# A change to a kernel

A Trainium2 kernel in raw Bass. Each change is traced through the code before it is run; then its result is given, and at the end why.

## The inputs

From the reference program:

~~~python
D_MODEL = 1024
BATCH = 1
SEQ = 256
DEPTH = 1
HEAD_DIM = 64
SWA_Q_HEADS = 8
SWA_KV_HEADS = 2
SWA_GROUP = SWA_Q_HEADS // SWA_KV_HEADS
WINDOW = 128
FOX_HEADS = 4
MLA_HEADS = 4
MLA_Q_RANK = 256
MLA_KV_RANK = 128
MLA_NOPE_DIM = 64
MLA_ROPE_DIM = 32
MLA_V_DIM = 64
ROPE_THETA = 10000.0
REL_BUCKETS = 32
REL_MAX_DIST = 128
D_FF = 2816
CONV_WIDTH = 3
Q_BLOCK = 128
EPS = 1e-6
NEG_INF = -1e30
SWA_WIDTH = SWA_Q_HEADS * HEAD_DIM
FOX_WIDTH = FOX_HEADS * HEAD_DIM
MLA_WIDTH = MLA_HEADS * MLA_V_DIM
MIX_WIDTH = SWA_WIDTH + FOX_WIDTH + MLA_WIDTH
SWA_COLS = (SWA_Q_HEADS + 2 * SWA_KV_HEADS) * HEAD_DIM
FOX_COLS = 3 * FOX_HEADS * HEAD_DIM + FOX_HEADS
MLA_COLS = MLA_Q_RANK + MLA_KV_RANK + MLA_ROPE_DIM
IN_COLS = SWA_COLS + FOX_COLS + MLA_COLS
MLA_QK_DIM = MLA_NOPE_DIM + MLA_ROPE_DIM
GLA_HEADS = 4
GLA_DK = 64
GLA_DV = 128
GLA_KEY_W = GLA_HEADS * GLA_DK
GLA_VAL_W = GLA_HEADS * GLA_DV
GLA_GATE_RANK = 16
GLA_GATE_NORMALIZER = 16.0
GLA_CHUNK = 64
def setup_inputs(seed=0):
    out = dict(first_inputs(seed))
    for name, value in second_inputs(seed + 1).items():
        if name != "x":
            out[name + "_2"] = value
    return out
def setup_inputs(seed=0):
    import zlib
    import numpy as np
    out = dict(_drawn_inputs(seed))
    spreads = {}
    factors = {'swa_sinks': 3.383,
     'b_alpha_2': 4.084,
     'gla_norm_g_2': 3.243,
     'pool_scale_2': 3.422,
     'b_router_group_2': 17.685,
     'b_router_expert_2': 27.131,
     'norm2_g_2': 2.881}
    for name, (base, spread) in spreads.items():
        noise = np.random.default_rng([zlib.crc32(name.encode()), seed]).standard_normal(out[name].shape)
        drawn = base * np.exp(spread * noise) if base else spread * noise
        out[name] = __import__('jax').numpy.asarray(drawn.astype(out[name].dtype))
    for name, factor in factors.items():
        out[name] = (out[name] * factor).astype(out[name].dtype)
    return out
~~~

## The kernel

This version passes the check below. Parts that the changes do not touch are left out, as marked.

~~~python
import math
from contextlib import ExitStack
import numpy as np
import concourse.bass as bass
from concourse import mybir
from concourse.alu_op_type import AluOpType as ALU
P = 128
S = 256
TT = S // P
D = 1024
KD = D // P
HD = 64
SWA_HEADS, SWA_KV, FOX_HEADS, MLA_HEADS = 8, 2, 4, 4
HEADS = SWA_HEADS + FOX_HEADS + MLA_HEADS
WINDOW = 128
NOPE, ROPE = 64, 32
HALF = ROPE // 2
MLA_QK = NOPE + ROPE
Q_RANK, KV_RANK = 256, 128
BUCKETS, MAX_DIST = 32, 128
D_FF = 2816
FF_CHUNK = 256
FF_CHUNKS = D_FF // FF_CHUNK
FF_TILES = D_FF // P
EPS = 1e-6
NEG = -1e30
GLA_HEADS, GLA_DK, GLA_DV, GLA_RANK, GLA_CHUNK = 4, 64, 128, 16, 64
GLA_KEY, GLA_VAL = GLA_HEADS * GLA_DK, GLA_HEADS * GLA_DV
GATE_NORMALIZER = 16.0
POOL_WINDOWS = (2, 4, 8, 16)
POOL_G = len(POOL_WINDOWS)
PAD = max(POOL_WINDOWS)
GROUPS, PER_GROUP = 4, 8
EXPERTS = GROUPS * PER_GROUP
TOP_K = 2
SLOTS = S * TOP_K
SB = SLOTS // P
CH = 64
MORE = S // CH - 1
TASKS = SLOTS // CH
D_EXP = 256
NORM_PARTS = (2, 4, 6, 2, 2, 2, 2, 8, 2, 1, 1)
RING = 6
UNIT = 2048
U_PROJ = 0
U_WOUT = U_PROJ + 8
U_FFN = U_WOUT + 4
U_GLA = U_FFN + 3 * FF_CHUNKS
U_BRANCH = U_GLA + 16
U_WOUT2 = U_BRANCH + 4
U_EXP = U_WOUT2 + 4
UNITS = U_EXP + 3 * EXPERTS
class Columns:
    def __init__(self):
        self.at, self.size = {}, 0
    def add(self, name, n):
        self.at[name] = (self.size, self.size + n)
        self.size += n
    def __getitem__(self, name):
        a, b = self.at[name]
        return slice(a, b)
CC = Columns()
# ... lines 63 to 68 left out
VC = Columns()
# ... lines 70 to 73 left out
RC = Columns()
# ... lines 75 to 77 left out
SC = Columns()
# ... lines 79 to 82 left out
def parts_before(event):
    return sum(NORM_PARTS[:event])
def roots_of(event):
    return 2 if NORM_PARTS[event] == 2 else 1
def roots_before(event):
    return sum(roots_of(e) for e in range(event))
class Chain:
    def __init__(self, engine, sem):
        self.engine, self.sem, self.n, self.extra = engine, sem, 0, 0
    def mark(self, instruction):
        instruction.then_inc(self.sem, 1)
        self.n += 1
    def sync(self):
        self.engine.wait_ge(self.sem, self.n + self.extra)
    def __call__(self, instruction):
        self.mark(instruction)
        self.sync()
def build(nc, x_in, units_in, const_in, vec_in, rows_in, small_in, out):
    fp32, i32, f32r = mybir.dt.float32, mybir.dt.int32, mybir.dt.float32r
    ACT = mybir.ActivationFunctionType
    AX = mybir.AxisListType
    MUL, ADD, SUB, MAX, MIN, EQ, GT = ALU.mult, ALU.add, ALU.subtract, ALU.max, ALU.min, ALU.is_equal, ALU.is_gt
    ds = bass.ds
    mm = nc.tensor.matmul
    line_dram = nc.dram_tensor("line_scratch", [SWA_HEADS, P, P + S], fp32, kind="Internal").ap()
    ctx = ExitStack()
    with ctx:
        def sb(name, shape, dt=fp32):
            return ctx.enter_context(nc.sbuf_tensor(name, shape, dt))
        def sem(name):
            return ctx.enter_context(nc.semaphore(name))
# ... lines 114 to 116 left out
        with nc.sbuf_tensor("rows", [P, RC.size], fp32) as rows:
# ... lines 118 to 122 left out
        X = sb("X", [P, TT, D])
        with nc.sbuf_tensor("HN", [P, TT, D], fp32) as HN:
            pass
        third_high = sb("third_high", [P, UNIT], f32r)
        with nc.sbuf_tensor("HT", [P, KD, S], fp32) as HT:
            pass
        XW = sb("xw", [P, 2, KD, 2 * CH], f32r)
# ... lines 130 to 134 left out
        ARENA = 22600
# ... lines 136 to 139 left out
        psum = ctx.enter_context(nc.psum_tensor("psum", [P, 8, 512], fp32))
        with nc.sbuf_tensor("arena", [P, ARENA], fp32) as arena:
            pass
        with ExitStack() as space:
            def parts_tensor(name, shape):
                return [space.enter_context(nc.sbuf_tensor(f"{name}_{part}", [P, *shape], f32r))
                        for part in ("high", "low")]
            space.enter_context(nc.sbuf_tensor("ffn_float32", [P, FFN_FLOAT32], fp32))
            HTH, HTL = parts_tensor("ht", (KD, S))
            AFH, AFL = parts_tensor("af", (2, 2, S))
            FWH, FWL = parts_tensor("ffn_w", (2, UNIT))
        with ExitStack() as space:
            space.enter_context(nc.sbuf_tensor("experts_float32", [P, EXPERTS_FLOAT32], fp32))
            YH = space.enter_context(nc.sbuf_tensor("weighted", [P, 2, D], f32r))
            W = space.enter_context(nc.sbuf_tensor("token_onehot", [P, 2, S], f32r))
            EWH, EWL = parts_tensor("expert_w", (2, UNIT))
        class Arena:
            def __init__(self):
                self.at = 0
            def tile(self, *dims):
                n = math.prod(dims)
                v = arena[:, self.at:self.at + n]
                self.at += n
                assert self.at <= ARENA, self.at
                if len(dims) == 1:
                    return v
                names = "abcd"[:len(dims)]
                return v.rearrange(f"p ({' '.join(names)}) -> p {' '.join(names)}",
                                   **{k: d for k, d in zip(names[1:], dims[1:])})
        def c_(name):
            return const[:, CC[name]]
        def v_(name, i):
            a = VC[name].start + i
            return vec[:, a:a + 1]
        def r_(name):
            return rows[:, RC[name]]
        def s_(name):
            return small[:, SC[name]]
        ident, ones, tri, stri, btri = c_("ident"), c_("ones"), c_("tri"), c_("stri"), c_("btri")
        causal, iota = c_("causal"), c_("iota")
        A = Arena()
        bias = A.tile(SWA_HEADS, P + S)
        line = A.tile(P + S)
        QA, KA, VA = A.tile(4, S), A.tile(S), A.tile(TT, P)
        QF, KF, VF = A.tile(2, S), A.tile(2, S), A.tile(TT, 256)
        CQ, CK = A.tile(TT, Q_RANK), A.tile(TT, 164)
        CQT, CKT = A.tile(2, S), A.tile(S)
        QM, KM = A.tile(TT, MLA_HEADS, MLA_QK), A.tile(TT, MLA_HEADS, MLA_QK)
        VM = A.tile(TT, MLA_HEADS, HD)
        QMT, KMT = A.tile(MLA_HEADS, S), A.tile(MLA_HEADS, S)
        QR = A.tile(TT, MLA_HEADS + 1, ROPE)
        rot = A.tile(4, TT, (MLA_HEADS + 1) * HALF)
        FT = A.tile(S)
        fz, fabs, fexp, flog, flf = (A.tile(TT, FOX_HEADS) for _ in range(5))
        NS = 3
        SM = A.tile(NS, P + S + 2)
        PT = A.tile(2, 3, P)
        O = A.tile(TT, D)
        nmax, psums, rsum = A.tile(HEADS, 2), A.tile(HEADS, 2), A.tile(HEADS, 2)
        A = Arena()
        U = A.tile(2, 4, S)
        G = A.tile(2, 2, S)
        AF = A.tile(2, 2, S)
        T2 = A.tile(TT, D)
        assert A.at <= FFN_FLOAT32
        A = Arena()
        AL = A.tile(S)
        SP = arena[:, A.at:A.at + KD * S].rearrange("p (a b) -> p a b", a=KD)
        z2, zabs, zexp, LA = A.tile(TT, GLA_KEY), A.tile(TT, GLA_KEY), A.tile(TT, GLA_KEY), A.tile(TT, GLA_KEY)
        BC, EB, ENB, KE = A.tile(2, S), A.tile(2, S), A.tile(2, S), A.tile(2, S)
        DEC = A.tile(2, 4)
        QD, KDE, KEND = A.tile(2, S), A.tile(2, S), A.tile(2, S)
        QZ = A.tile(2, TT, 2, P)
        KET, V = A.tile(TT, GLA_KEY), A.tile(TT, GLA_VAL)
        ST = A.tile(TT, GLA_HEADS, P)
        SS = A.tile(3, 2, S)
        OHN, OT = A.tile(TT, GLA_VAL), A.tile(4, S)
        UP, PA, PB = A.tile(POOL_G, PAD + S), A.tile(POOL_G, PAD + S), A.tile(POOL_G, PAD + S)
        PM, YP, RS = A.tile(POOL_G, S), A.tile(POOL_G, S), A.tile(4, S)
        SG = A.tile(KD, S)
        T1a, T1b = A.tile(2, S), A.tile(2, S)
        A = Arena()
        NR = GROUPS + EXPERTS
        LG = A.tile(TT, NR)
        EM, EQX, CAND, OH1, OH2, M, RK, PR = (A.tile(TT, EXPERTS) for _ in range(8))
        g4a, g4b, g4c, g4d = (A.tile(TT, GROUPS) for _ in range(4))
        col = A.tile(16, TT)
        CNT, CUM, START = A.tile(EXPERTS), A.tile(EXPERTS), A.tile(EXPERTS)
        NJ = EXPERTS * MORE
        MF, MC, MS, MB, onesrow = (A.tile(NJ) for _ in range(5))
        TASK, total_f = A.tile(5, TASKS), A.tile(1)
        PG = A.tile(TT, SLOTS)
        TOH = PG.rearrange("p a b -> p (a b)")[:, 0:TASKS * NJ].rearrange("p (a b) -> p a b", a=TASKS)
        TMUL = A.tile(TASKS, NJ)
        XS = A.tile(KD, SLOTS + CH)
        RN, RH, RW = A.tile(TT, EXPERTS), A.tile(TT, TOP_K, P), A.tile(TT, TOP_K, 2 * EXPERTS)
        TW = A.tile((MORE + 1) * 2 * EXPERTS)
        TS, UG = A.tile(2 * D_EXP), A.tile(2 * D_EXP)
        SL, AT = A.tile(D_EXP), A.tile(D_EXP)
        AE, XWT = A.tile(2, P), A.tile(KD, CH)
# ... lines 240 to 251 left out
        lat_hn, lat_tr, lat_ct, lat_up, q_split, qk_rot, qk_tr, qmt_sb, kmt_sb = map(
            sem, ("lat_hn", "lat_tr", "lat_ct", "lat_up", "q_split", "qk_rot", "qk_tr", "qmt_sb", "kmt_sb"))
        fz_ready, flog_ready, flf_ready, ft_done, ft_sb = map(
            sem, ("fz_ready", "flog_ready", "flf_ready", "ft_done", "ft_sb"))
        s_done, s_read, mx_ready, exp_done, pt_done, pt_sb, pv_done, o_sb = map(
            sem, ("s_done", "s_read", "mx_ready", "exp_done", "pt_done", "pt_sb", "pv_done", "o_sb"))
        hi_ready, lo_ready, ht_hi, ht_lo, af_parts = map(sem, ("hi_ready", "lo_ready", "ht_hi", "ht_lo", "af_parts"))
        tap_last, gate_conv, gelu_done, act_ready = map(
            sem, ("tap_last", "gate_conv", "gelu_done", "act_ready"))
        al_done, al_sb, z_done, z_abs, z_log, la_ready, bc_done, exps_done = map(
            sem, ("al_done", "al_sb", "z_done", "z_abs", "z_log", "la_ready", "bc_done", "exps_done"))
        g_dve, g_act, kend_tr, kend_sb, v_sb, st_done, st_sb, inc_done, states_ready, o_done, ohn_ready = map(
            sem, ("g_dve", "g_act", "kend_tr", "kend_sb", "v_sb", "st_done", "st_sb", "inc_done",
                  "states_ready", "o_done", "ohn_ready"))
        ot_tr, ot_sb, pool_in, pool_sums, pm_ready, pool_done, yp_sb, merged = map(
            sem, ("ot_tr", "ot_sb", "pool_in", "pool_sums", "pm_ready", "pool_done", "yp_sb", "merged"))
        lg_done, top_in, top_exp, top_e, top_eexp, m_ready, rank_done, pg_ready = map(
            sem, ("lg_done", "top_in", "top_exp", "top_e", "top_eexp", "m_ready", "rank_done", "pg_ready"))
        total_ready, tasks_ready = sem("total_ready"), sem("tasks_ready")
        xs_done, xs_dve, xs_act = map(sem, ("xs_done", "xs_dve", "xs_act"))
        table_in, table_done, table_sb = map(sem, ("table_in", "table_done", "table_sb"))
        pad_zero, starts_ready, xw_hi, xw_lo, low_half, up_summed, silu_done, at_ready, at_tr, ae_ready = map(
            sem, ("pad_zero", "starts_ready", "xw_hi", "xw_lo", "low_half", "up_summed", "silu_done", "at_ready",
                  "at_tr", "ae_ready"))
        y_hi, y_lo, scattered = map(sem, ("y_hi", "y_lo", "scattered"))
        more_loaded, more_xw, more_up, more_silu, more_at, more_tr, more_ae, more_hi, more_lo, more_scattered = map(
            sem, ("more_loaded", "more_xw", "more_up", "more_silu", "more_at", "more_tr", "more_ae", "more_hi",
                  "more_lo", "more_scattered"))
        more_in, more_table, more_table_sb, more_added = map(
            sem, ("more_in", "more_table", "more_table_sb", "more_added"))
        out_ready, out_stored, final_x = sem("out_ready"), sem("out_stored"), sem("final_x")
        up_conv, pool_zero = sem("up_conv"), sem("pool_zero")
        dve_steps, act_steps, pool_steps = sem("dve_steps"), sem("act_steps"), sem("pool_steps")
        block = ctx.enter_context(nc.Block())
        def unit(engine, n, i=0):
            engine.wait_ge(unit_loaded[n % RING], 16 * (n // RING + 1) + 16 * i)
            return ring[:, n % RING, :]
        def splits(n):
            if n < U_GLA:
                return n - U_FFN + 1
            k = n - U_EXP
            return 3 * FF_CHUNKS + k + 1 - max(k - 1, 0) // 3
        def splits_per_turn(n):
            return RING if n < U_GLA else 4
        def gate_of(e):
            return U_EXP if e == 0 else U_EXP - 1 + 3 * e
        def down_of(e):
            return UNITS - 1 if e == EXPERTS - 1 else U_EXP + 4 + 3 * e
        def parts_slot(n):
            if n < U_GLA:
                return FWH[:, n % 2, :], FWL[:, n % 2, :]
            if n != U_EXP and (n - U_EXP) % 3 != 2:
                return EWH[:, 1, :], EWL[:, 1, :]
            e = (n - U_EXP + 1) // 3
            return (EWH[:, 0, :], EWL[:, 0, :]) if e % 2 == 0 else (third_high[:, :], third_low[:, :])
        def slot_free_at(n):
            if n < U_GLA:
                return n - 1 if n >= U_FFN + 2 else None
            if n != U_EXP and (n - U_EXP) % 3 != 2:
                e = (n - U_EXP) // 3
                return gate_of(e - 1) + 2 if e >= 1 else None
            e = (n - U_EXP + 1) // 3
            return gate_of(e - 2) + 1 if e >= 2 else None
        def split_hi(act, n, i=0):
            w = unit(act, n, i)
            if slot_free_at(n) is not None:
                act.wait_ge(unit_used, i * RING + slot_free_at(n))
            nc.scalar.activation(parts_slot(n)[0], w, ACT.Copy).then_inc(hi_ready, 1)
        def split_lo(dve, n, i=0):
            dve.wait_ge(hi_ready, i * splits_per_turn(n) + splits(n))
            h, l = parts_slot(n)
            nc.vector.tensor_tensor(l, ring[:, n % RING, :], h.bitcast(fp32), SUB).then_inc(lo_ready, 1)
        def proj_bank(i):
            return psum[:, i % 8, :].rearrange("p (a b) -> p a b", a=2)
# ... lines 326 to 363 left out
        def _(pe):
            busy_with = HT[:, :, :].rearrange("p a b -> p (a b)")
            def stay_busy(count, bank=0, data=busy_with):
                for _ in range(count):
                    mm(psum[:, bank, :], ident, data[:, 0:512], start=True, stop=True)
            def transposes(stage):
                pe.wait_ge(hn_dve, stage + 1)
                pe.wait_ge(hn_act, stage + 1)
                for b in range(KD // 2):
                    for k in range(2):
                        for tt in range(TT):
                            at = k * S + tt * P
                            last = nc.tensor.transpose(psum[:, b, at:at + P],
                                                       HN[:, tt, (2 * b + k) * P:(2 * b + k + 1) * P], ident)
                    last.then_inc(tr_done, 1)
            def ht_ready(stage):
                pe.wait_ge(ht_dve, stage + (stage < 2))
                pe.wait_ge(ht_act, stage + (stage < 2))
            def features(bank, w, half, stride=FF_CHUNK):
                for k in range(KD):
                    last = mm(psum[:, bank, half * S:half * S + S], w[:, k * stride + half * P:k * stride + half * P + P],
                              HT[:, k, :], start=k == 0, stop=k == KD - 1)
                return last
            def tokens(bank, w, a, n, at):
                for tt in range(TT):
                    for k in range(KD):
                        last = mm(psum[:, bank, tt * S + at:tt * S + at + n] if n != P else
                                  psum[:, bank, at + tt * P:at + tt * P + n],
                                  HT[:, k, tt * P:(tt + 1) * P], w[:, k * FF_CHUNK + a:k * FF_CHUNK + a + n],
                                  start=k == 0, stop=k == KD - 1)
                return last
            def rows_out(n0, count, lhs, ready=None):
                for j in range(count):
                    if ready is not None:
                        pe.wait_ge(ready, max(j + 1, 2))
                    w = unit(pe, n0 + j)
                    for kk in range(2):
                        for tt in range(TT):
                            for n in range(2):
                                last = mm(psum[:, 4 + 2 * tt + n, :], lhs[:, 2 * j + kk, tt * P:(tt + 1) * P],
                                          w[:, kk * D + n * 512:kk * D + n * 512 + 512],
                                          start=j == 0 and kk == 0, stop=j == count - 1 and kk == 1)
                    last.then_inc(unit_used, 1)
# ... lines 407 to 411 left out
            for i in range(8):
                if i == 3:
                    pe.wait_ge(const_loaded, 16)
                    pe.wait_ge(small_loaded, 16)
                    mm(psum[0:SWA_HEADS, 4, 0:P + S], s_("rel")[0:BUCKETS, :], c_("bucket")[0:BUCKETS, :],
                       start=True, stop=True).then_inc(line_done, 1)
                if i == 4:
                    pe.wait_ge(line_sb, 1)
# ... lines 420 to 445 left out
            mm(psum[0:FOX_HEADS, 6, 0:S], flf[:, 0, :], const[:, CC["tri"].start:CC["ones"].stop],
               start=True, stop=False)
            mm(psum[0:FOX_HEADS, 6, P:S], flf[:, 1, :], tri, start=False, stop=True).then_inc(ft_done, 1)
            pe.wait_ge(lat_ct, 1)
            pe.wait_ge(evac_act, 4)
# ... lines 451 to 490 left out
            def value_tile(h, tt):
                if h < SWA_HEADS:
                    return VA[:, tt, HD * (h // 4):HD * (h // 4) + HD]
                if h < SWA_HEADS + FOX_HEADS:
                    return VF[:, tt, HD * (h - SWA_HEADS):HD * (h - SWA_HEADS) + HD]
                return VM[:, tt, h - SWA_HEADS - FOX_HEADS, :]
            logits(0)
            logits(1)
            for h in range(HEADS):
# ... lines 500 to 513 left out
                mm(o[:, HD:P], PT[:, h % 2, 1, :], value_tile(h, 0), start=True, stop=False)
                mm(o[:, HD:P], PT[:, h % 2, 2, :], value_tile(h, 1), start=False, stop=True).then_inc(pv_done, 1)
            stay_busy(7)
            transposes(1)
# ... lines 518 to 521 left out
            def parts(n, i=0):
                pe.wait_ge(lo_ready, i * splits_per_turn(n) + splits(n))
                return parts_slot(n)
            def by_parts(o, l, r, start, stop):
                pairs = ((0, 0), (0, 1), (1, 0))[0:2 * len(l) - 1]
                for a, b in pairs:
                    last = mm(o, l[a], r[b], start=start and (a, b) == pairs[0], stop=stop and (a, b) == pairs[-1])
                return last
            def ffn_up(c, n0, i=0, first=False):
                for g in range(2):
                    w = parts(n0 + g, i)
                    for half in range(2):
                        for k in range(KD):
                            if first and g == 0 and half == 0 and k % 2 == 0:
                                pe.wait_ge(ht_lo, k // 2 + 1)
                            a = k * FF_CHUNK + half * P
                            last = by_parts(psum[:, 2 * (c % 2) + g, half * S:half * S + S],
                                            [v[:, a:a + P] for v in w], (HTH[:, k, :], HTL[:, k, :]),
                                            k == 0, k == KD - 1)
                    last.then_inc(unit_used, 1)
            def ffn_down(c, n0, i=0, ready=None, first=False, final=False):
                pe.wait_ge(act_ready, ready)
                w = parts(n0, i)
                for kk in range(2):
                    for tt in range(TT):
                        for n in range(2):
                            a = kk * D + n * 512
                            last = by_parts(psum[:, 4 + 2 * tt + n, :],
                                            [v[:, c % 2, kk, tt * P:(tt + 1) * P] for v in (AFH, AFL)],
                                            [v[:, a:a + 512] for v in w], first and kk == 0, final and kk == 1)
                last.then_inc(unit_used, 1)
            ffn_up(0, U_FFN, first=True)
            for c in range(2):
                ffn_up(c + 1, U_FFN + 2 + 3 * c)
                ffn_down(c, U_FFN + 4 + 3 * c, ready=c + 1, first=c == 0)
            with pe.Fori(0, (FF_CHUNKS - 3) // 2) as i:
                for c in (2, 3):
                    ffn_up(c + 1, U_FFN + 2 + 3 * c, i)
                    ffn_down(c, U_FFN + 4 + 3 * c, i, ready=i * 2 + (c + 1))
            ffn_down(FF_CHUNKS - 1, U_FFN + 3 * FF_CHUNKS - 1, ready=FF_CHUNKS, final=True)
            stay_busy(12, 2)
            transposes(3)
            ht_ready(3)
            al = s_("a_low").rearrange("p (k n) -> p k n", k=KD)
            for k in range(KD):
                last = mm(psum[0:GLA_RANK, 4, 0:S], al[:, k, :], HT[:, k, :], start=k == 0, stop=k == KD - 1)
            last.then_inc(al_done, 1)
            def gla_unit(j, bank, major=features):
                w = unit(pe, U_GLA + j)
                if major is tokens:
                    last = tokens(bank, w, 0, 256, 0)
                else:
                    features(bank, w, 0)
                    last = features(bank, w, 1)
                last.then_inc(unit_used, 1)
# ... lines 577 to 681 left out
            mm(psum[:, 5, 2 * EXPERTS:3 * EXPERTS], ones, M[:, 0, :], start=True, stop=False)
            mm(psum[:, 5, 2 * EXPERTS:3 * EXPERTS], ones, M[:, 1, :], start=False, stop=True).then_inc(rank_done, 1)
            stay_busy(3, 7)
            pe.wait_ge(pg_ready, 1)
# ... lines 686 to 693 left out
            def expert_up(g, x, w, ks=range(KD)):
                for k in ks:
                    for part in w:
                        last = mm(psum[:, 0, g * D_EXP:(g + 1) * D_EXP], x[:, k, :],
                                  part[:, k * D_EXP:(k + 1) * D_EXP], start=k == 0 and part is w[0],
                                  stop=k == KD - 1 and part is w[-1])
                return last
            def expert_turn():
                for f in range(2):
                    last = nc.tensor.transpose(psum[:, 1, f * CH:(f + 1) * CH], AT[0:CH, f * P:(f + 1) * P],
                                               ident[0:CH, 0:CH])
                return last
            def expert_down(w):
                for n in range(2):
                    for f in range(2):
                        a = f * D + n * 512
                        last = mm(psum[:, 2 + n, :], AE[:, f, :], w[:, a:a + 512], start=f == 0, stop=f == 1)
                return last
            def scatter(par, tt, bank, first=False, final=False):
                for n in range(2):
                    last = mm(psum[:, bank + n, :], W[:, par, tt * P:(tt + 1) * P], YH[:, par, n * 512:(n + 1) * 512],
                              start=first, stop=final)
                return last
            def table(at):
                for tt in range(TT):
                    for a in range(TOP_K):
                        last = mm(psum[:, 1, at:at + 2 * EXPERTS], RH[:, tt, a, :], RW[:, tt, a, :],
                                  start=tt == 0 and a == 0, stop=tt == TT - 1 and a == TOP_K - 1)
                return last
# ... lines 723 to 755 left out
            for tt in range(TT):
                scatter((EXPERTS - 1) % 2, tt, 4 + 2 * tt, final=True).then_inc(y_done, 1)
            pe.wait_ge(total_ready, 1)
            total = pe.value_load(totali[0:1, 0:1], min_val=0, max_val=TASKS)
            with pe.If(total > 0):
# ... lines 761 to 763 left out
                with pe.Fori(0, total) as t:
# ... lines 765 to 777 left out
                    for tt in range(TT):
                        scatter(0, tt, 2, first=True, final=True).then_inc(more_scattered, 1)
                        pe.wait_ge(more_added, t * 2 + (tt + 1))
                pe.nop()
            pe.nop()
        @block.scalar
        def _(act):
            step = Chain(act, act_steps)
            def mean_squares(event, parts, ready=None):
                assert len(parts) == NORM_PARTS[event]
                at = D
                for n, part in enumerate(parts):
                    if ready is not None:
                        act.wait_ge(x_ready, ready + n)
                    size = part.free_size()
                    if at + size > D:
                        if event + n > 0:
                            act.wait_ge(squares_summed, parts_before(event) + n)
                        at = 0
                    nc.scalar.activation(junk[:, at:at + size], part, ACT.Square, scale=size ** -0.5,
                                         accum_out=ms[:, event, n:n + 1]).then_inc(squares_summed, 1)
                    at += size
            def norm(event, stage, ready=None):
                mean_squares(event, [X[:, tt, :] for tt in range(TT)], ready)
                act.wait_ge(rstd_ready, roots_before(event) + 2)
                nc.scalar.activation(HN[:, 1, :], X[:, 1, :], ACT.Copy, scale=rstd[:, event, 1:2]).then_inc(hn_act, 1)
            def take_transposes(stage, gain):
                for b in (1, 3):
                    act.wait_ge(tr_done, 4 * stage + b + 1)
                    for k in range(2):
                        last = nc.scalar.activation(HT[:, 2 * b + k, :], psum[:, b, k * S:(k + 1) * S], ACT.Copy,
                                                    scale=v_(gain, 2 * b + k))
                last.then_inc(ht_act, 1)
            def copy(out_, in_):
                return nc.scalar.activation(out_, in_, ACT.Copy)
            act.wait_ge(x_loaded, 16)
# ... lines 814 to 816 left out
            act.wait_ge(unit_used, U_PROJ + 3)
            copy(VF, proj_bank(2)).then_inc(evac_act, 1)
            act.wait_ge(evac_dve, 2)
            mean_squares(1, [CQ[:, 0, :], CQ[:, 1, :], CK[:, 0, 0:P], CK[:, 1, 0:P]])
            act.wait_ge(unit_used, U_PROJ + 4)
            copy(KA, psum[:, 3, 0:S])
            copy(VA, psum[:, 3, S:2 * S].rearrange("p (a b) -> p a b", a=TT)).then_inc(evac_act, 1)
            act.wait_ge(unit_used, U_PROJ + 6)
            copy(QA[:, 2:4, :], proj_bank(5)).then_inc(evac_act, 1)
            act.wait_ge(fz_ready, 1)
            step(nc.scalar.activation(fexp, fabs, ACT.Exp, scale=-1.0))
            nc.scalar.activation(flog, fexp, ACT.Ln, bias=1.0).then_inc(flog_ready, 1)
            act.wait_ge(unit_used, U_PROJ + 8)
            copy(KF, proj_bank(7)).then_inc(evac_act, 1)
            act.wait_ge(lat_up, 1)
            for tt in range(TT):
# ... lines 833 to 855 left out
            for n in range(2):
                split_hi(act, U_FFN + n)
            act.wait_ge(unit_used, U_FFN)
            mean_squares(3, [psum[:, 4 + 2 * tt:6 + 2 * tt, :].rearrange("p a b -> p (a b)") for tt in range(TT)])
            norm(4, 2, 1)
# ... lines 861 to 867 left out
            def ffn(c, i=0):
                if c < FF_CHUNKS - 1:
                    split_hi(act, U_FFN + 2 + 3 * c, i)
                act.wait_ge(unit_used, i * 6 + (U_FFN + 1 + 3 * c if c else U_FFN + 2))
                for g in range(2):
                    for f in range(2):
                        at = i * 4 + (2 * c + g * FF_TILES + f)
                        last = nc.scalar.activation(
                            U[:, c % 2, 2 * g + f, :], psum[:, 2 * (c % 2) + g, f * S:(f + 1) * S], ACT.Identity,
                            bias=vec[:, ds(at + cb, 1)], scale=vec[:, ds(at + (c0 + 2 * 2 * FF_TILES), 1)])
                    last.then_inc(tap_last, 1)
                if c < FF_CHUNKS - 1:
                    split_hi(act, U_FFN + 3 + 3 * c, i)
                act.wait_ge(gate_conv, i * 2 + (c + 1))
                nc.scalar.activation(G[:, c % 2], U[:, c % 2, 0:2, :], ACT.Gelu_apprx_tanh).then_inc(gelu_done, 1)
                split_hi(act, U_FFN + 4 + 3 * c if c < FF_CHUNKS - 1 else U_GLA - 1, i)
            ffn(0)
            ffn(1)
            with act.Fori(0, (FF_CHUNKS - 3) // 2) as i:
                ffn(2, i)
                ffn(3, i)
            ffn(FF_CHUNKS - 1)
            act.wait_ge(unit_used, U_GLA)
            mean_squares(5, [psum[:, 4 + 2 * tt:6 + 2 * tt, :].rearrange("p a b -> p (a b)") for tt in range(TT)])
            norm(6, 3, 3)
            take_transposes(3, "norm1")
            act.wait_ge(al_done, 1)
            copy(AL[0:GLA_RANK, :], psum[0:GLA_RANK, 4, 0:S]).then_inc(al_sb, 1)
            act.wait_ge(z_abs, 1)
            step(nc.scalar.activation(zexp, zabs, ACT.Exp, scale=-1.0))
            nc.scalar.activation(zabs, zexp, ACT.Ln, bias=1.0).then_inc(z_log, 1)
            for j in range(2):
                act.wait_ge(unit_used, U_GLA + 3 + j)
                copy(V[:, :, j * S:(j + 1) * S], proj_bank(2 + j)).then_inc(v_sb, 1)
            act.wait_ge(bc_done, 1)
            step.mark(copy(BC, psum[:, 4, :].rearrange("p (a b) -> p a b", a=2)))
            nc.scalar.activation(EB, psum[:, 4, :].rearrange("p (a b) -> p a b", a=2), ACT.Exp)
            nc.scalar.activation(ENB, psum[:, 4, :].rearrange("p (a b) -> p a b", a=2), ACT.Exp, scale=-1.0)
            step.sync()
            for f in range(2):
                for n in range(S // GLA_CHUNK):
# ... lines 909 to 912 left out
            for j in range(2):
                act.wait_ge(unit_used, U_GLA + 5 + j)
                copy(UP[:, 2 * j:2 * j + 2, PAD:PAD + S], proj_bank(6 + j)).then_inc(pool_in, 1)
            act.wait_ge(kend_tr, 1)
            copy(KET, proj_bank(0)).then_inc(kend_sb, 1)
            act.wait_ge(o_done, 2)
            mean_squares(7, [psum[:, b, n * P:(n + 1) * P] for b in (1, 4) for n in range(4)])
            for j in range(2):
                act.wait_ge(unit_used, U_GLA + 7 + j)
                nc.scalar.activation(RS[:, 2 * j:2 * j + 2, :], proj_bank(6 + j), ACT.Silu).then_inc(g_act, 1)
            for dst, first in ((SG, 8), (SP, 12)):
                for j in range(4):
                    act.wait_ge(unit_used, U_GLA + first + j + 1)
                    nc.scalar.activation(dst[:, 2 * j:2 * j + 2, :], proj_bank((2, 3, 0, 5)[j]),
                                         ACT.Sigmoid).then_inc(g_act, 1)
# ... lines 928 to 940 left out
            def window(dst, at):
                return copy(dst, XS[:, :, ds(at, CH)])
            def window_hi(e, i=0):
                at = act.value_load(starti[0:1, ds(i * 2 + e, 1)], min_val=0, max_val=SLOTS)
                window(XW[:, e % 2, :, 0:CH], at).then_inc(xw_hi, 1)
            def low_rows(e, i=0):
                act.wait_ge(unit_used, i * RING + (gate_of(e) + 2))
                copy(TS[0:CH, :], psum[CH:P, 0, :]).then_inc(low_half, 1)
            def silu(e, i=0):
                act.wait_ge(up_summed, i * 2 + (e + 1))
                nc.scalar.activation(SL[0:CH, :], UG[0:CH, 0:D_EXP], ACT.Silu).then_inc(silu_done, 1)
            def turned(e, i=0):
                act.wait_ge(at_tr, i * 2 + (e + 1))
                copy(AE.rearrange("p f (d n) -> p f d n", d=2),
                     psum[:, 1, 0:2 * CH].rearrange("p (f n) -> p f n", f=2).unsqueeze(2).to_broadcast([P, 2, 2, CH])
                     ).then_inc(ae_ready, 1)
            def high_results(par, weight):
                return nc.scalar.activation(YH[:, par, :], psum[:, 2:4, :].rearrange("p a b -> p (a b)"), ACT.Copy,
                                            scale=TW[:, ds(weight, 1)])
            def results(e, i=0):
                if e == 0:
                    act.wait_ge(table_sb, 1)
                act.wait_ge(unit_used, i * RING + (down_of(e) + 1))
                if e >= 2:
                    act.wait_ge(scattered, i * 2 + (e - 1))
                high_results(e % 2, i * 2 + (EXPERTS + e)).then_inc(y_hi, 1)
# ... lines 967 to 1017 left out
        def _(pool):
# ... lines 1019 to 1021 left out
            def inverse_roots(event):
                n = NORM_PARTS[event] // roots_of(event)
                for k in range(roots_of(event)):
                    pool.wait_ge(eps_added, roots_before(event) + k + 1)
                    nc.gpsimd.tensor_tensor(rstd[:, event, k * n:(k + 1) * n], mse[:, event, k * n:(k + 1) * n],
                                            neghalf[:, 0:n], ALU.pow).then_inc(rstd_ready, 1)
# ... lines 1028 to 1037 left out
            def activations(c, i=0):
                pool.wait_ge(gelu_done, i * 2 + (c + 1))
                pool.wait_ge(up_conv, i * 2 + (c + 1))
                up = U[:, c % 2, 2:4, :]
                nc.gpsimd.tensor_tensor(AF[:, c % 2], G[:, c % 2], up, MUL).then_inc(af_parts, 1)
                nc.gpsimd.tensor_tensor(AFH[:, c % 2], G[:, c % 2], up, MUL).then_inc(af_parts, 1)
                pool.wait_ge(af_parts, i * 4 + 2 * (c + 1))
                nc.gpsimd.tensor_tensor(AFL[:, c % 2], AF[:, c % 2], AFH[:, c % 2].bitcast(fp32), SUB
                                        ).then_inc(act_ready, 1)
            with pool.Fori(0, FF_CHUNKS // 2) as i:
                activations(0, i)
                activations(1, i)
            activations(FF_CHUNKS - 1)
            for event in (5, 6):
                inverse_roots(event)
            pool.wait_ge(pool_zero, 1)
            pool.wait_ge(pool_in, 2)
            t0 = PAD
            for n, (dst, src, g) in enumerate(((PA, UP, 0), (PB, PA, 1), (PA, PB, 2), (PB, PA, 3))):
                shift = 1 << n
                last = nc.gpsimd.tensor_tensor(dst[:, g:, t0:], src[:, g:, t0:], src[:, g:, t0 - shift:PAD + S - shift],
                                               ADD)
                if n < 3:
                    last.then_inc(pool_steps, 1)
                    steps += 1
# ... lines 1063 to 1066 left out
            def window_lo(e, i=0):
                at = pool.value_load(starti[0:1, ds(i * 2 + e, 1)], min_val=0, max_val=SLOTS)
                pool.wait_ge(xw_hi, i * 2 + (e + 1))
                nc.gpsimd.tensor_tensor(XW[:, e % 2, :, CH:], XS[:, :, ds(at, CH)], XW[:, e % 2, :, 0:CH].bitcast(fp32),
                                        SUB).then_inc(xw_lo, 1)
            pool.wait_ge(starts_ready, 1)
            for e in range(4):
# ... lines 1074 to 1080 left out
        def _(dve):
            step = Chain(dve, dve_steps)
            V_ = nc.vector
            tt_op, ts_op, stt = V_.tensor_tensor, V_.tensor_scalar, V_.scalar_tensor_tensor
            def add_eps(event):
                n = NORM_PARTS[event] // roots_of(event)
                for a in range(0, NORM_PARTS[event], n):
                    dve.wait_ge(squares_summed, parts_before(event) + a + n)
                    ts_op(mse[:, event, a:a + n], ms[:, event, a:a + n], EPS, None, ADD).then_inc(eps_added, 1)
            def roots_ready(event, n=None):
                dve.wait_ge(rstd_ready, roots_before(event) + (n or roots_of(event)))
            def norm(event):
                add_eps(event)
                roots_ready(event, 1)
                ts_op(HN[:, 0, :], X[:, 0, :], rstd[:, event, 0:1], None, MUL).then_inc(hn_dve, 1)
            def take_transposes(stage, gain):
                for b in (0, 2):
                    dve.wait_ge(tr_done, 4 * stage + b + 1)
                    for k in range(2):
                        last = ts_op(HT[:, 2 * b + k, :], psum[:, b, k * S:(k + 1) * S], v_(gain, 2 * b + k), None, MUL)
                last.then_inc(ht_dve, 1)
            def add_branch(event, row):
                add_eps(event)
                for tt in range(TT):
                    roots_ready(event, tt + 1)
                    stt(T2[:, tt, :], psum[:, 4 + 2 * tt:6 + 2 * tt, :].rearrange("p a b -> p (a b)"),
                        rstd[:, event, tt:tt + 1], r_(row), MUL, MUL).then_inc(t2_ready, 1)
                    dve.wait_ge(t2_ready, 2 * (event == 5) + tt + 1)
                    tt_op(X[:, tt, :], X[:, tt, :], T2[:, tt, :], ADD).then_inc(x_ready, 1)
# ... lines 1110 to 1132 left out
            dve.wait_ge(flog_ready, 1)
            stt(flf, fz, 0.0, flog, MIN, SUB).then_inc(flf_ready, 1)
            dve.wait_ge(unit_used, U_PROJ + 7)
            V_.tensor_copy(QF, proj_bank(6)).then_inc(evac_dve, 1)
# ... lines 1137 to 1171 left out
            def take_probs(h):
                dve.wait_ge(pt_done, h + 1)
                if h >= 2:
                    dve.wait_ge(pv_done, h - 1)
                V_.tensor_copy(PT[:, h % 2], psum[:, 6 + h % 2, 0:3 * P].rearrange("p (a b) -> p a b", a=3)).then_inc(pt_sb, 1)
            def take_outputs(g):
                dve.wait_ge(pv_done, 4 * g + 4)
                step(V_.reciprocal(rsum[:, 4 * g:4 * g + 4, :], psums[:, 4 * g:4 * g + 4, :]))
                src = psum[:, 2 + g % 2, :].rearrange("p (h t n) -> p h t n", h=4, t=TT)
                for tt in range(TT):
                    last = tt_op(O[:, tt, 4 * g * HD:(4 * g + 4) * HD].rearrange("p (h n) -> p h n", h=4), src[:, :, tt, :],
                                 rsum[:, 4 * g:4 * g + 4, tt:tt + 1].to_broadcast([P, 4, HD]), MUL)
                last.then_inc(o_sb, 1)
            dve.wait_ge(bias_loaded, 32)
            for h in range(HEADS):
# ... lines 1187 to 1199 left out
                V_.tensor_reduce(nmax[:, h, 0:1], b[:, 0:P + 1], AX.X, MAX, negate=True)
                V_.tensor_reduce(nmax[:, h, 1:2], b[:, P + 1:P + S + 2], AX.X, MAX, negate=True).then_inc(mx_ready, 1)
                if h >= 1:
                    take_probs(h - 1)
# ... lines 1204 to 1226 left out
            def ffn(c, i=0):
                if c < FF_CHUNKS - 1:
                    split_lo(dve, U_FFN + 2 + 3 * c, i)
                for g in range(2):
                    dve.wait_ge(tap_last, i * 4 + (2 * c + 1 + g))
                    for back in (1, 2):
                        for f in range(2):
                            at = i * 4 + (2 * c + g * FF_TILES + f)
                            u = U[:, c % 2, 2 * g + f, back:S]
                            ins = stt(u, psum[:, 2 * (c % 2) + g, f * S:(f + 1) * S - back],
                                      vec[:, ds(at + (c0 + (2 - back) * 2 * FF_TILES), 1)], u, MUL, ADD)
                            if back == 2 and f == 1:
                                ins.then_inc(gate_conv if g == 0 else up_conv, 1)
                            else:
                                step.mark(ins)
                        if back == 1:
                            step.sync()
                if c < FF_CHUNKS - 1:
                    split_lo(dve, U_FFN + 3 + 3 * c, i)
                split_lo(dve, U_FFN + 4 + 3 * c if c < FF_CHUNKS - 1 else U_GLA - 1, i)
            ffn(0)
            ffn(1)
            at0 = step.n
            with dve.Fori(0, (FF_CHUNKS - 3) // 2) as i:
                step.extra = i * 12
                ffn(2, i)
                ffn(3, i)
                assert step.n - at0 == 12
            step.n, step.extra = at0 + 12 * ((FF_CHUNKS - 3) // 2), 0
            ffn(FF_CHUNKS - 1)
            add_branch(5, "ffn_post")
            dve.wait_ge(x_ready, 4)
            norm(6)
            take_transposes(3, "norm1")
            V_.memset(QZ, 0.0)
            V_.memset(ST, 0.0)
            for t_ in (UP, PA, PB):
                last = V_.memset(t_[:, :, 0:PAD], 0.0)
            last.then_inc(pool_zero, 1)
            dve.wait_ge(pool_zero, 1)
            dve.wait_ge(z_done, 1)
            step(tt_op(z2, psum[:, 5, :].rearrange("p (a b) -> p a b", a=TT),
                       r_("b_alpha").unsqueeze(1).to_broadcast([P, TT, GLA_KEY]), ADD))
            stt(zabs, z2, -1.0, z2, MUL, MAX).then_inc(z_abs, 1)
            dve.wait_ge(z_log, 1)
            step(stt(z2, z2, 0.0, zabs, MIN, SUB))
            ts_op(LA, z2, 1.0 / GATE_NORMALIZER, None, MUL).then_inc(la_ready, 1)
            dve.wait_ge(exps_done, 1)
            dve.wait_ge(unit_used, U_GLA + 2)
            step(stt(QD, proj_bank(0), GLA_DK ** -0.5, EB, MUL, MUL))
            for c in range(2):
# ... lines 1278 to 1315 left out
            step.sync()
            tt_op(PM[:, :, 0:PAD], PM[:, :, 0:PAD], UP[:, :, PAD:2 * PAD], SUB).then_inc(pm_ready, 1)
            dve.wait_ge(pool_done, 1)
            for g in range(POOL_G):
# ... lines 1320 to 1348 left out
            def by_group(v):
                return v.rearrange("p (g e) -> p g e", g=GROUPS)
            def spread(v, n):
                return v.unsqueeze(2).to_broadcast([P, TT, n])
            def first_max(onehot, eq, cand, values, maximum, index, n):
                step(V_.tensor_reduce(maximum, values, AX.X, MAX))
                step(tt_op(eq, values, spread(maximum, n), EQ))
                step(stt(cand, eq, -1000.0, iota[:, 0:n].unsqueeze(1).to_broadcast([P, TT, n]), MUL, ADD))
                step(V_.tensor_reduce(index, cand, AX.X, MIN))
                step(tt_op(onehot, cand, spread(index, n), EQ))
            gmax, gidx, e1, dlt, ex, gp, den, w1, w2, e2, idx, d1, d2, r1, r2 = (col[:, n, :] for n in
                                                                         (0, 1, 2, 3, 4, 5, 6, 7, 8, 9, 10, 11, 12, 13, 14))
            first_max(g4d, g4b, g4c, LG[:, :, 0:GROUPS], gmax, gidx, GROUPS)
            tt_op(g4a, LG[:, :, 0:GROUPS], spread(gmax, GROUPS), SUB).then_inc(top_in, 1)
            for tt in range(TT):
                step.mark(tt_op(by_group(EM[:, tt]), by_group(LG[:, tt, GROUPS:NR]),
# ... lines 1365 to 1373 left out
            tt_op(M, OH1, OH2, ADD).then_inc(m_ready, 1)
            tt_op(dlt, e2, e1, SUB).then_inc(top_e, 1)
            dve.wait_ge(top_exp, 1)
            step(V_.tensor_reduce(gp, g4b, AX.X, ADD))
# ... lines 1378 to 1413 left out
            def by_pass(v):
                return v.rearrange("p (e c) -> p e c", e=EXPERTS)
            shape = [P, TASKS, NJ]
            def count_passes():
                step(tt_op(by_pass(MF), cnt_j, pass_of, GT))
                step(V_.tensor_reduce(total_f, MF, AX.X, ADD))
                V_.tensor_copy(totali[:, :], total_f).then_inc(total_ready, 1)
            def list_passes():
# ... lines 1422 to 1432 left out
                V_.tensor_copy(taski[:, :], TASK.rearrange("p a b -> p (a b)")).then_inc(tasks_ready, 1)
            def tokens_of(par, column):
                return ts_op(W[:, par, :], iota[:, 0:S], TW[:, ds(column, 1)], None, EQ)
            def low_results(par, column):
                y = YH[CH:P, par, :]
                return stt(y, psum[CH:P, 2:4, :].rearrange("p a b -> p (a b)"), TW[CH:P, ds(column + EXPERTS, 1)],
                           y.bitcast(fp32), MUL, SUB)
            def results(e, i=0):
                if e >= 2:
                    dve.wait_ge(scattered, i * 2 + (e - 1))
                tokens_of(e % 2, i * 2 + e)
                dve.wait_ge(y_hi, i * 2 + (e + 1))
                low_results(e % 2, i * 2 + e).then_inc(y_lo, 1)
            def sum_halves(e, i=0):
                dve.wait_ge(low_half, i * 2 + (e + 1))
                tt_op(UG[0:CH, :], psum[0:CH, 0, :], TS[0:CH, :], ADD).then_inc(up_summed, 1)
            def activations(e, i=0):
                dve.wait_ge(silu_done, i * 2 + (e + 1))
                if e >= 1:
                    dve.wait_ge(at_tr, i * 2 + e)
                tt_op(AT[0:CH, :], SL[0:CH, :], UG[0:CH, D_EXP:], MUL).then_inc(at_ready, 1)
            def experts(e, i=0):
                if e >= 1:
                    results(e - 1, i)
                if e < EXPERTS - 2:
                    split_lo(dve, gate_of(e + 2), i)
                if e < EXPERTS - 1:
                    sum_halves(e + 1, i)
                if e < EXPERTS - 2:
                    split_lo(dve, gate_of(e + 2) + 1, i)
                if e < EXPERTS - 1:
                    activations(e + 1, i)
# ... lines 1465 to 1515 left out
            for tt in range(TT):
# ... lines 1517 to 1521 left out
                dve.wait_ge(final_x, tt + 1)
                stt(HN[:, tt, :], X[:, tt, :], rstd[:, 9 + tt, 0:1], r_("final"), MUL, MUL).then_inc(out_ready, 1)
def constants():
    c = np.zeros((P, CC.size), np.float32)
# ... lines 1526 to 1558 left out
    c[:, CC["pass_of"]] = np.tile(CH * (1 + np.arange(MORE)), EXPERTS)
    return c
def by_columns(w, width=FF_CHUNK):
    K, N = w.shape
    return w.reshape(K // P, P, N // width, width).transpose(2, 1, 0, 3).reshape(N // width, P, UNIT)
def by_rows(w):
    K, N = w.shape
    return w.reshape(K // (2 * P), 2, P, N).transpose(0, 2, 1, 3).reshape(K // (2 * P), P, UNIT)
def interleaved(gate, up, down):
    order = [gate[0], up[0]]
    for n in range(len(gate) - 1):
        order += [gate[n + 1], up[n + 1], down[n]]
    return order + [down[-1]]
def kernel(**inputs):
# ... lines 1573 to 1583 left out
    F = FOX_HEADS * HD
# ... lines 1585 to 1614 left out
    def by_k(w):
        return w.reshape(-1, P, w.shape[1]).transpose(1, 0, 2).reshape(P, -1)
# ... lines 1617 to 1627 left out
    args = [nc.dram_tensor(k, v.shape, mybir.dt.float32, kind="ExternalInput").ap() for k, v in arrays.items()]
    out = nc.dram_tensor("out", [TT, P, D], mybir.dt.float32, kind="ExternalOutput").ap()
# ... lines 1630 to 1633 left out
~~~

## The check

Each version is built for the chip and then run in the instruction-level simulator with its race detector on. The run must end, and the outputs must be finite and agree with the reference within bounds. A version can fail by a data race, a semaphore race, a deadlock, NaN or inf, wrong values, a read of memory that it has not written, or a refusal by the build. The simulator fills memory that was never written with NaN and refuses most reads of bytes that still belong to an earlier tile.

## Change 1, to the kernel above

~~~diff
--- before.py
+++ after.py
@@ -269,6 +269,7 @@
             sem, ("lg_done", "top_in", "top_exp", "top_e", "top_eexp", "m_ready", "rank_done", "pg_ready"))
         total_ready, tasks_ready = sem("total_ready"), sem("tasks_ready")
         xs_done, xs_dve, xs_act = map(sem, ("xs_done", "xs_dve", "xs_act"))
+        last_high = sem("last_high")
         table_in, table_done, table_sb = map(sem, ("table_in", "table_done", "table_sb"))
         pad_zero, starts_ready, xw_hi, xw_lo, low_half, up_summed, silu_done, at_ready, at_tr, ae_ready = map(
             sem, ("pad_zero", "starts_ready", "xw_hi", "xw_lo", "low_half", "up_summed", "silu_done", "at_ready",
@@ -1047,7 +1048,6 @@
             with pool.Fori(0, FF_CHUNKS // 2) as i:
                 activations(0, i)
                 activations(1, i)
-            activations(FF_CHUNKS - 1)
             for event in (5, 6):
                 inverse_roots(event)
             pool.wait_ge(pool_zero, 1)
@@ -1254,6 +1254,15 @@
                 assert step.n - at0 == 12
             step.n, step.extra = at0 + 12 * ((FF_CHUNKS - 3) // 2), 0
             ffn(FF_CHUNKS - 1)
+            par = (FF_CHUNKS - 1) % 2
+            dve.wait_ge(gelu_done, FF_CHUNKS)
+            dve.wait_ge(up_conv, FF_CHUNKS)
+            for kk in range(2):
+                step.mark(tt_op(AF[:, par, kk], G[:, par, kk], U[:, par, 2 + kk], MUL))
+                tt_op(AFH[:, par, kk], G[:, par, kk], U[:, par, 2 + kk], MUL).then_inc(last_high, 1)
+            step.sync()
+            dve.wait_ge(last_high, 2)
+            tt_op(AFL[:, par], AF[:, par], AFH[:, par].bitcast(fp32), SUB).then_inc(act_ready, 1)
             add_branch(5, "ffn_post")
             dve.wait_ge(x_ready, 4)
             norm(6)
~~~

### Trace

1. Hunks in diff order.
 - A semaphore `last_high` is added.
 - Pool loses `activations(FF_CHUNKS - 1)`, with its waits on `gelu_done`, `up_conv` and `af_parts`, its writes of AF, AFH and AFL slot 0, and one `act_ready` increment.
 - DVE gains, after `ffn(FF_CHUNKS - 1)`, two waits, four multiplies, `step.sync()`, a wait on `last_high`, and a subtract that increments `act_ready`.

2. New name: `sem("last_high")` is created before the block opens. Its only increments are the two AFH multiplies, its only wait is `dve.wait_ge(last_high, 2)`, and both sit outside any loop. The count closes at 2.

3. Removed Pool block, index by index. `FF_CHUNKS // 2` is 5, so Pool still runs chunks 0 to 9 and ends with `af_parts` at 20 and `act_ready` contributions 1 to 10. Pool then waits on `eps_added` for event 5, which DVE supplies after the new code. No printed wait needs `af_parts` at 22; that side closes.

4. Operands of the new DVE work: `par` is 10 % 2 = 0. G, U, AF, AFH and AFL are all SBUF, each slice `[P, S]` or `[P, 2, S]`, starting at partition 0. AFH and AFL are f32r outputs, as `split_lo` already writes on DVE. `U[:, par, 2 + kk]` covers the up halves 2 and 3, matching `U[:, c % 2, 2:4, :]`. Values agree with the Pool version.

5. Does DVE read finished data? `gelu_done` at 11 means that ACT's chunk 10 Gelu is complete. `up_conv` at 11 comes from `back == 2 and f == 1`. The f = 0 up tap of that pass is only marked; is it complete? `step.sync()` after the multiplies is too late for the kk = 0 multiply. That f = 0 instruction is earlier on DVE, followed by f = 1, whose completion is waited on. The Trainium skill calls the VectorE queue strict FIFO and says that one intervening DVE op removes the stale read, and Pool relied on the same `up_conv` signal for both halves. The two `split_lo` position is the last one only, since c = 10 skips the first two. This closes.

6. Subtract inputs: the AF multiplies are covered by `step.sync()`, the AFH multiplies by `last_high` 2. DVE-to-DVE read-after-write is therefore waited on.

7. Are the slot 0 buffers free? Their last users are chunk 8: Pool's writes, and PE's `ffn_down(8)`. PE order is `ffn_up(9)`, `ffn_down(8)`, `ffn_up(10)`, `ffn_down(9)`. ACT's chunk 10 waits `unit_used` at `U_FFN + 31`, that is units 0 to 30, which includes `ffn_up(10)` and so `ffn_down(8)`. That one waited `act_ready` 9, the end of Pool's chunk 8. DVE reaches this through `gelu_done`; the memory is ordered.

8. Deadlock? ACT increments `gelu_done` 11 after `gate_conv` 11, which DVE issues before its new wait. ACT's split of unit 32 needs `unit_used` at `U_FFN + 31`, already met. PE's last `ffn_down` needs `act_ready` 11, which is 10 from Pool plus 1 from DVE. `add_branch(5)` then gets its squares from ACT after PE finishes. No cycle.

9. `act_ready` now has two incrementing engines. Is the DVE increment ordered after Pool's tenth? PE waits `act_ready >= 10` for `ffn_down(9)`: in the loop, i = 3 and c = 3 give 6 + 4 = 10. Earlier every increment came from Pool in order.
 - Pool's chunk 9 starts on `gelu_done` 10 and `up_conv` 10, and ends with its subtract.
 - DVE's new subtract depends on `gelu_done` 11, `up_conv` 11 and its own steps.
 - ACT's chunk 10 depends on `unit_used` at `U_FFN + 31`, which PE reaches after `ffn_up(10)`, before PE waits `act_ready >= 10`.
 - The split of unit 32 waits the same `U_FFN + 31`, not `U_FFN + 32`, so it does not need `ffn_down(9)` either.

10. Following that chain, the latest `act_ready` value it rests on is 9, from `ffn_down(8)`. Nothing on DVE, ACT or PE up to the new subtract waits for Pool's chunk 9. So with `act_ready` at 9, either Pool's chunk 9 subtract or DVE's chunk 10 subtract can bring it to 10. In the second case PE would run `ffn_down(9)` on AFH and AFL slot 1 while Pool still writes AFL there. In likely timing Pool finishes first, but the wait is ambiguous by the orderings alone.

11. Weighing: memory slots, operands, counts and progress close. The fault is the wait for 10, which unordered increments from Pool and DVE can both meet. A possible data race on AFL slot 1 follows from the same gap, but it needs Pool to be late, whereas the missing order between increments is there on every schedule. The forecast is a semaphore race.

Verdict before the run: it fails with a semaphore race (chance of passing: 10 in 100).

### Result

The version failed with a semaphore race.

~~~text
SemaphoreRace: DVE (I-4063) increments semaphore 160:act_ready from 10 to 11 and is not ordered after PE (I-1348)'s wait for it >= 10, which can be met by Pool (I-3383) (incremented it to 10) and also by this update: on hardware the wait may pass after either.
~~~

## Trying a fix

Steps 9 and 10 found this: the message's DVE increment of `act_ready` from 10 to 11 is the new AFL subtract, and PE's wait for 10 is `ffn_down(9)`. The repair can order that subtract after Pool's tenth increment; a DVE wait on `act_ready` does.

~~~diff
--- before.py
+++ after.py
@@ -1263,4 +1263,5 @@
             step.sync()
             dve.wait_ge(last_high, 2)
+            dve.wait_ge(act_ready, FF_CHUNKS - 1)
             tt_op(AFL[:, par], AF[:, par], AFH[:, par].bitcast(fp32), SUB).then_inc(act_ready, 1)
             add_branch(5, "ffn_post")
~~~

DVE's increment now follows all ten of Pool's, so it cannot stand in for the one that PE counts. Pool's chunk 9 needs only `gelu_done` 10 and `up_conv` 10, both due before this wait, so no cycle arises. The remaining risk is a second fault behind the first, such as a same-engine read of the f = 0 up tap or a reuse of AF's bytes in left-out lines; the printed orderings make that unlikely. Chance of passing: 88 in 100.

The patched version passed the check.

The run confirms that waiting for Pool's tenth increment removes the reported race; the patched version was not run on a chip. "Pool's chunk 9 needs only `gelu_done` 10 and `up_conv` 10" leaves out `af_parts` at 20, which Pool's own multiplies supply. The patch cures the fault and keeps the move to DVE. It gives up the overlap of DVE's last subtract with Pool's chunk 9; a separate semaphore that DVE's subtract increments and PE's last `ffn_down` awaits, both in place of `act_ready`, would keep it.

## Why change 1 failed

The message shows half of the deciding rule: an increment that a wait did not count is safe when ordered after that wait, or after the increments that it counted. As changed, DVE's increment had neither order; the patch supplies the second. Before the change Pool alone incremented the semaphore, in order.

On a chip the result can be wrong: the skill pages call the engines independent processors synchronised only by semaphores, so a late Pool would let PE read `AFH` and `AFL` slot 1 unfinished. Not run.

The trace in hindsight. The forecast was right. Steps 9 and 10 decided it, and both hold: the wait value 6 + 4 = 10, and a DVE chain resting on no `act_ready` value above 9. Step 9 asks for an order after Pool's tenth increment, and the patched version passed with just that. The first result settles the missing order of the two increments. The possible data race on `AFL` slot 1 is not in the message; the patched version does not have it, since its `act_ready` reaches 10 only through Pool.

To carry over. When the last round of a job moves to another engine and keeps incrementing the same counting semaphore, check that its increment is ordered after each earlier wait that it could meet, here PE's wait for 10, or after the increments which that wait counts, and not only that the total still comes out.
